# A change to a kernel

A Trainium2 kernel in raw Bass. Each change is traced through the code before it is run; then its result is given, and at the end why.

## The inputs

From the reference program:

~~~python
D_MODEL = 1024
BATCH = 1
SEQ = 1024
DEPTH = 1
MIX_WIDTH = D_MODEL
HEAD_DIM = 64
ATTN_WIDTH = MIX_WIDTH // 2
N_Q_HEADS = ATTN_WIDTH // HEAD_DIM
N_KV_HEADS = 2
KV_WIDTH = N_KV_HEADS * HEAD_DIM
TOK_WIDTH = MIX_WIDTH - ATTN_WIDTH
N_TOK_HEADS = TOK_WIDTH // HEAD_DIM
N_IN = ATTN_WIDTH + 2 * KV_WIDTH + 2 * TOK_WIDTH
CHUNK = 128
Q_BLOCK = 128
GRID_W = 64
ROPE_THETA = 10000.0
D_FF = 2816
CONV_W = 3
N_MOD = 6
EPS = 1e-6
SSM_D_INNER = D_MODEL
SSM_HEAD_DIM = 64
SSM_HEADS = SSM_D_INNER // SSM_HEAD_DIM
SSM_GROUPS = 4
SSM_STATE = 128
SSM_CONV = 4
SSM_CHUNK = 128
SSM_CONV_DIM = SSM_D_INNER + 2 * SSM_GROUPS * SSM_STATE
ATT_D = D_MODEL
ATT_HEAD_DIM = 64
ATT_HEADS = ATT_D // ATT_HEAD_DIM
ATT_BLOCK = 128
RMS_EPS = 1e-6
IN_SPLITS = (SSM_D_INNER, SSM_CONV_DIM, SSM_HEADS, ATT_D, ATT_D, ATT_D, ATT_HEADS, ATT_D, D_MODEL, D_MODEL)
IN_COLS = SSM_D_INNER + SSM_CONV_DIM + SSM_HEADS + 4 * ATT_D + ATT_HEADS + 2 * D_MODEL
_drawn_inputs = setup_inputs
def setup_inputs(seed=0):
    out = dict(first_inputs(seed))
    for name, value in second_inputs(seed + 1).items():
        if name != "x":
            out[name + "_2"] = value
    return out
def setup_inputs(seed=0):
    import zlib
    import numpy as np
    out = dict(_drawn_inputs(seed))
    spreads = {}
    factors = {'b_ada': 2.739,
     'g_norm1': 3.273,
     'g_q': 8.0,
     'g_k': 8.0,
     'g_tok_v': 6.277,
     'b_s': 8.0,
     'g_attn_out': 3.711,
     'g_tok_out': 4.104,
     'g_norm2': 3.174,
     'b_conv': 8.0,
     'conv_b_2': 2.815}
    for name, (base, spread) in spreads.items():
        noise = np.random.default_rng([zlib.crc32(name.encode()), seed]).standard_normal(out[name].shape)
        drawn = base * np.exp(spread * noise) if base else spread * noise
        out[name] = __import__('jax').numpy.asarray(drawn.astype(out[name].dtype))
    for name, factor in factors.items():
        out[name] = (out[name] * factor).astype(out[name].dtype)
    return out
~~~

## The kernel

This version passes the check below. Parts that the changes do not touch are left out, as marked.

~~~python
from contextlib import ExitStack
import numpy as np
import concourse.bass as bass
from concourse import mybir
F32 = mybir.dt.float32
F32R = mybir.dt.float32r
ACT = mybir.ActivationFunctionType
ALU = mybir.AluOpType
AX = mybir.AxisListType.X
T = 1024
KT = 8
NFF = 22
EPS = 1e-6
NEG = -1.0e30
# ... lines 15 to 23 left out
def plan():
    s = [("a", m, k) for m in (1, 0) for k in range(KT)]
    later = [("a", m, k) for m in (2, 4, 3, 5) for k in range(KT)]
# ... lines 27 to 33 stand in the diff
    f0 = 0
    s += [("w", "up", 0), ("w", "up", NFF)]
# ... lines 36 to 52 left out
class Queues:
    ENG = ("pe", "act", "dve", "pool", "sp")
    def __init__(self, nc, ctx):
        self.q = {e: [] for e in self.ENG}
        self.sem = {e: ctx.enter_context(nc.semaphore("done_" + e)) for e in self.ENG if e != "sp"}
        self.n = {e: 0 for e in self.sem}
        self.seen = {e: {} for e in self.ENG}
# ... lines 60 to 62 left out
        for i in range(self.ndma):
            self.sem["d%d" % i] = ctx.enter_context(nc.semaphore("dma%d" % i))
    def wait(self, eng, toks):
        for s, v in sorted(toks, key=lambda t: -t[1]):
            if self.seen[eng].get(s, 0) < v:
                self.seen[eng][s] = v
                sem = self.sem[s]
                self.q[eng].append(lambda e, sem=sem, v=v: e.wait_ge(sem, v))
    def op(self, eng, fn, toks=(), inc=True):
        self.wait(eng, toks)
        if not inc:
            self.q[eng].append(fn)
            return None
        self.n[eng] += 1
        sem = self.sem[eng]
        self.q[eng].append(lambda e: fn(e).then_inc(sem, 1))
        return (eng, self.n[eng])
    def pe(self, fn, toks=(), inc=True):
        return self.op("pe", fn, toks, inc)
    def act(self, fn, toks=()):
        return self.op("act", fn, toks)
    def dve(self, fn, toks=()):
        return self.op("dve", fn, toks)
    def pool(self, fn, toks=()):
        return self.op("pool", fn, toks)
    def dma(self, out, in_, toks=()):
        i = self.di % self.ndma
        self.di += 1
        if self.dn[i]:
            self.wait("sp", [("d%d" % i, self.dn[i])])
        self.wait("sp", toks)
        self.dn[i] += 16
        sem = self.sem["d%d" % i]
        self.q["sp"].append(lambda e: e.dma_start(out, in_).then_inc(sem, 16))
        return ("d%d" % i, self.dn[i])
    def sofar(self):
        return [(e, n) for e, n in self.n.items() if n]
def v3(ap, n=128):
    return ap.rearrange("p (c n) -> p c n", n=n)
class Kernel:
# ... lines 103 to 111 left out
        self.ht = at("ht", 16 * 1024, F32R, 36 * kb)
# ... lines 113 to 124 left out
        self.col = small("col", 128)
# ... lines 126 to 130 left out
        self.dec = small("dec", 128)
        self.sm = small("sm", 128)
        self.sm_i = 0
        self.sm_read = [[] for _ in range(8)]
        self.c_id, self.c_one, self.c_bd, self.c_perm, self.c_last, self.c_mask, self.mask01 = (
            self.cst[:, 128 * i:128 * i + 128] for i in range(7))
        self.ps = [nc.alloc_psum_tensor("ps%d" % i, [128, 1024], F32) for i in range(4)]
        self.made = [[] for _ in range(8)]
        self.taken = [[] for _ in range(8)]
        self.hready = [[[] for _ in range(8)] for _ in range(2)]
        self.hused = []
# ... lines 142 to 151 left out
        self.stored = {}
        self.mods = {}
    def w(self, i, n=1):
        return self.wf[:, i * 1024:(i + n) * 1024]
    def wrr(self, i, n=1):
        return self.wr[:, i * 1024:(i + n) * 1024]
    def p(self, name, j=0, n=1):
        o = POFF[name] + j
        return self.par[:, o:o + n]
    def hth(self, k):
        return self.ht[:, k * 1024:(k + 1) * 1024]
    def htl(self, k):
        return self.ht[:, (8 + k) * 1024:(9 + k) * 1024]
    def htlf(self, k):
        return self.htf[:, (8 + k) * 1024:(9 + k) * 1024]
    def mod(self, m, j):
        return self.col[:, 8 + 8 * m + j:9 + 8 * m + j]
    def full(self, pair):
        return self.made[2 * pair] + self.made[2 * pair + 1]
# ... lines 171 to 188 left out
        src = self.raw[:, s * 1024:(s + 1) * 1024]
# ... lines 190 to 222 left out
        last = later[-1] if later else len(self.plan) - 1
# ... lines 224 to 227 left out
        ps = self.ps[3][:, 512:520]
# ... lines 229 to 234 left out
        t2 = k.dve(lambda e: e.tensor_tensor(o, ps, self.p("b_ada", 8 * m, 8), ALU.add),
                   [t] + self.c)
        self.taken[7] = [t2]
        self.mods[m] = [t2]
    def fetch(self, key, count=2):
        if self.cur != key:
            i = self.wlist[self.wi]
            assert self.plan[i][1:] == key, (self.plan[i], key)
            self.ahead(i, count)
            self.wi += 1
            self.cur, self.cur_i = key, i
        return self.slot_of[self.cur_i]
    def two(self, key_a, pair_a, key_b, pair_b, first=KT):
        sa, sb = self.fetch(key_a, 1), self.fetch(key_b, 1)
        gens = [self.dense(key, pair, halves=(h,), slot=s)
                for h in (0, 1) for key, pair, s in ((key_a, pair_a, sa), (key_b, pair_b, sb))]
        if first < KT:
            for g in gens:
                for _ in range(first):
                    next(g)
        for a, b in (gens[0:2], gens[2:4]):
            for _ in zip(a, b):
                pass
    def dense(self, key, pair, kt=KT, n0=0, nk=None, x=None, halves=(0, 1), bank=None,
              slot=None):
        k = self.k
        s = self.fetch(key) if slot is None else slot
        nk = nk or kt
        ht = x is None
        if ht:
            x = [(self.hth(j), self.htl(j), (self.hready[0][j], self.hready[1][j]))
                 for j in range(8)]
        for h in halves:
            b = 2 * pair + (h if bank is None else bank)
            out = self.ps[pair][:, (b % 2) * 512:(b % 2 + 1) * 512]
            for j in range(kt):
                w0 = s * 2048 + n0 + j * (1024 // nk)
                wh = self.hl[:, w0:w0 + 128]
                wl = self.hl[:, w0 + 1024:w0 + 1152]
                xh, xl, xr = x[j]
                for q, (a, m) in enumerate(((wh, xh), (wh, xl), (wl, xh))):
                    last = j == kt - 1 and q == 2
                    t = k.pe(lambda e, a=a, m=m, q=q, j=j, last=last, out=out, h=h: e.matmul(
                        out, a, m[:, h * 512:(h + 1) * 512], start=(j == 0 and q == 0), stop=last),
                        self.taken[b] + self.hl_parted[s] + xr[h] if q == 0 else (), inc=last)
                if j < kt - 1:
                    yield
            self.made[b] = [t]
# ... lines 283 to 287 left out
    def run(self, gen):
        for _ in gen:
            pass
# ... lines 291 to 300 left out
    def split(self, src, ready, hi, lo, free, h, eng="dve"):
        k = self.k
        c = slice(h * 512, (h + 1) * 512)
        t1 = k.act(lambda e: e.activation(hi[:, c], src[:, c], ACT.Copy), ready + free)
# ... lines 305 to 317 stand in the diff
        for h in (0, 1):
            b = 2 * pair + h
            x = self.w(y_i)[:, h * 512:(h + 1) * 512]
            t = k.pe(lambda e, x=x, h=h: e.matmul(self.ps[pair][:, h * 512:(h + 1) * 512], mat, x,
                                                  start=True, stop=True),
# ... lines 323 to 338 stand in the diff
    def small(self):
# ... lines 340 to 351 stand in the diff
    def spread(self, r, i, ready, ncol, tmp_i, tmp_free, pair):
        k = self.k
        n = 128 // ncol
        tc = k.dve(lambda e: e.tensor_copy(
            self.w(tmp_i).rearrange("p (c n) -> p c n", n=n),
            r.unsqueeze(2).broadcast_to([128, 8 * ncol, n])), [ready] + tmp_free)
        self.sm_read[i] = [tc]
        for h in (0, 1):
            b = 2 * pair + h
            for c in range(4 * h, 4 * h + 4):
                t = k.pe(lambda e, c=c: e.matmul(
                    self.ps[pair][:, c * 128:(c + 1) * 128],
                    self.w(tmp_i)[:, c * 128:(c + 1) * 128], self.c_id, start=True, stop=True),
                    self.c + [tc] + self.taken[b], inc=(c % 4 == 3))
            self.made[b] = [t]
        return t
    def rnorm(self, tiles, ready, ncol, scale, eps_col, tmp_i, tmp_free, pair):
        self.sums(tiles, ready, ncol, pair)
        r, i, t = self.rsqrt(pair, ncol, scale, eps_col)
        return self.spread(r, i, t, ncol, tmp_i, tmp_free, pair)
    def keep(self, pair, r_i, free):
        t = self.k.act(lambda e: e.activation(self.w(r_i), self.ps[pair][:, :], ACT.Copy),
# ... lines 374 to 397 stand in the diff
            b = 2 * pair + h
            for c in range(4 * h, 4 * h + 4):
# ... lines 400 to 404 left out
    def stack_v(self, pair, tiles, free):
        k = self.k
        ps = v3(self.ps[pair][:, :])
        ta, td = [], []
# ... lines 409 to 422 left out
    def stack(self, src, ready, hi, lo, free, scale=1.0, twice=False):
        k = self.k
        ta, td = [], []
# ... lines 426 to 445 left out
        loads = [k.dma(self.par[:, :], d["par"]), k.dma(self.cst[:, :], d["cst"]),
                 k.dma(self.bsb[:, :], d["bsb"])]
        self.xt, self.early = [], []
# ... lines 449 to 455 left out
        self.eps, self.eps64, self.onev = (self.rcol[:, j:j + 1] for j in range(3))
        t1 = k.pool(lambda e: e.memset(self.eps, EPS))
        t2 = k.pool(lambda e: e.memset(self.eps64, 64.0 * EPS))
# ... lines 459 to 463 left out
    def norm1(self):
        k = self.k
        acc, adds = [], {}
# ... lines 467 to 472 left out
        rt = self.keep(0, 12, [])
        while self.np < 16:
            self.process()
        a = self.col[:, 64:72]
        ta = k.dve(lambda e: e.scalar_tensor_tensor(
            out=a, in0=self.col[:, 16:24], scalar=1.0, in1=self.p("g1", 0, 8), op0=ALU.add,
            op1=ALU.mult), self.mods[1] + self.c)
# ... lines 480 to 494 stand in the diff
        old = k.sofar()
        tab = [k.dma(self.w(COS), d["rope"][0], old), k.dma(self.w(SIN), d["rope"][1], old)]
        yfree, sfree = {0: old, 1: old}, {0: old, 1: old}
        self.f22 = old
        self.rot_used, self.ready = [], {}
# ... lines 500 to 619 left out
        for n in range(14):
# ... lines 621 to 628 left out
            next(t)
            tails.append(t)
# ... lines 631 to 637 stand in the diff
        A["n"] += len(steps)
        n = len(steps)
        def sc(s):
# ... lines 641 to 646 left out
            full = []
# ... lines 648 to 755 left out
        for s in range(-2, n + 2):
# ... lines 757 to 761 left out
            if late is not None and s + 2 >= n:
                for _ in range(5):
                    next(late, None)
            if 0 <= s < n:
                turn(s)
            if s + 2 < n:
# ... lines 768 to 827 stand in the diff
                                     tm.get(n - 2, last))
            tm[n] = acc
        self.xsum = acc
    def ffn(self):
        k = self.k
        old = k.sofar()
        a = self.col[:, 64:72]
        ta = k.dve(lambda e: e.scalar_tensor_tensor(
            out=a, in0=self.col[:, 40:48], scalar=1.0, in1=self.p("g2", 0, 8), op0=ALU.add,
# ... lines 837 to 850 stand in the diff
        tfree = [entry, entry]
        def conv(n, pair, i, free):
            x, ps = self.w(i), self.ps[pair]
            w0, w1, w2 = (self.p("wc", 44 * j + n) for j in range(3))
            t1 = k.act(lambda e: e.activation(x, ps[:, :], ACT.Identity, bias=self.p("bc", n),
                                              scale=w1), self.full(pair) + free)
            t2 = k.dve(lambda e: e.scalar_tensor_tensor(
                out=x[:, 1:T], in0=ps[:, 0:T - 1], scalar=w0, in1=x[:, 1:T], op0=ALU.mult,
                op1=ALU.add), self.full(pair) + [t1])
            t3 = k.dve(lambda e: e.scalar_tensor_tensor(
                out=x[:, 0:T - 1], in0=ps[:, 1:T], scalar=w2, in1=x[:, 0:T - 1], op0=ALU.mult,
                op1=ALU.add), [t2])
            self.took(pair, t1, t2, t3)
            return t3
# ... lines 865 to 884 left out
        acc1, acc2, tm1, tm2 = entry, entry, {}, {}
        for g, n in enumerate(FG):
# ... lines 887 to 890 left out
            for j in range(8):
# ... lines 892 to 903 left out
                if g == len(FG) - 1:
# ... lines 905 to 909 left out
                    acc2, _ = self.square_add(xr, [t], self.p("gf", j), j == 0, 23, acc2,
# ... lines 911 to 915 left out
        self.xsum, self.xgsum = acc1, acc2
    def norms2(self):
        k, d = self.k, self.d
        old = k.sofar()
# ... lines 920 to 963 stand in the diff
        te = k.act(lambda e: e.activation(E[r, :], E[r, :], ACT.Ln, bias=self.onev[r, :],
                                          scale=1.0), [t] + self.c)
        an = self.rcol[:, 3:4]
        ta = k.act(lambda e: e.activation(an[0:16, :], self.p("rowa")[0:16, :], ACT.Exp), self.c)
        m1 = k.pool(lambda e: e.memset(RW, 0.0), old)
        m2 = k.pool(lambda e: e.memset(ONE, 1.0), old)
        t1 = k.dve(lambda e: e.scalar_tensor_tensor(
            out=RW[0:16, :], in0=Y[0:16, :], scalar=0.0, in1=E[0:16, :], op0=ALU.max,
            op1=ALU.add), [m1, ty, te])
        t2 = k.dve(lambda e: e.scalar_tensor_tensor(
            out=A[32:48, :], in0=Y[32:48, :], scalar=0.0, in1=E[32:48, :], op0=ALU.min,
            op1=ALU.subtract), [ty, te, ta0])
# ... lines 976 to 978 left out
        for c in range(8):
            cc = slice(c * 128, (c + 1) * 128)
            sc.append(k.dve(lambda e, cc=cc: e.tensor_tensor_scan(
# ... lines 982 to 987 stand in the diff
        tm = self.keep(2, 23, old)
        self.tm, self.tmt = v3(self.w(23)), [tm]
        t = k.pe(lambda e: e.matmul(self.ps[2][:, 0:128], self.c_last, self.tm[:, :, 32:48],
                                    start=True, stop=True), [tm] + self.taken[4] + self.c)
        t1 = k.act(lambda e: e.activation(self.dec[:, :], self.ps[2][:, 0:128], ACT.Exp), [t])
        t2 = k.dve(lambda e: e.tensor_tensor(
            self.end[:, :].rearrange("p (c h) -> p c h", h=16),
            self.ps[2][:, 0:128].rearrange("p (c h) -> p c h", h=16), self.tm[:, :, 32:48],
            ALU.subtract), [t1, t, tm])
# ... lines 997 to 1002 stand in the diff
        t = k.act(lambda e: e.activation(x, self.ps[pair][:, :], ACT.Tanh, scale=0.5),
                  self.full(pair) + free())
        self.took(pair, t)
        t2 = k.pool(lambda e: e.tensor_scalar(x, x, 0.5, 0.5, ALU.mult, ALU.add), [t])
        self.stored[name, j] = k.dma(store[j], x, [t2])
# ... lines 1008 to 1014 stand in the diff
        def conv(n, pair, i, free):
            x, ps = w(i), self.ps[pair]
            tap = [self.p("wc2", 16 * j + n) for j in range(4)]
            t = k.act(lambda e: e.activation(x, ps[:, :], ACT.Identity, bias=self.p("bc2", n),
                                             scale=tap[3]), self.full(pair) + free)
            ts = [t]
            for s in (1, 2, 3):
                t = k.dve(lambda e, s=s, x=x: e.scalar_tensor_tensor(
                    out=x[:, s:T], in0=ps[:, 0:T - s], scalar=tap[3 - s], in1=x[:, s:T],
                    op0=ALU.mult, op1=ALU.add), self.full(pair) + [t])
                ts.append(t)
            self.took(pair, *ts)
            return k.act(lambda e: e.activation(x, x, ACT.Silu), [t])
# ... lines 1028 to 1037 left out
        def rows_of(hd, i, free):
            return k.dma(w(i), d["rows"][hd:hd + 1, :].partition_broadcast(128), free + self.rows)
        DT = (12, 13, 21, 19)
        last = {x: old for x in ("x0", "x1", "B", "C", "cb", "Bt", "xdt", "xde", "prev", "d0", "d1",
# ... lines 1042 to 1047 stand in the diff
            a = slice(64 * (q % 2), 64 * (q % 2) + 64)
            t = k.act(lambda e: e.activation(e_t[a, :], x[a, :], ACT.Exp),
                      [rows[q]] + last["e%d" % (q // 2)])
            ts = [k.dve(lambda e, c=c: e.tensor_scalar(
                x[:, c * 128:(c + 1) * 128], x[:, c * 128:(c + 1) * 128],
                self.tm[:, c, 32 + hd:33 + hd], 0.0, ALU.subtract, ALU.min),
                [t, rows[q]] + self.tmt) for c in range(8)]
            t2 = k.act(lambda e: e.activation(x, x, ACT.Exp), ts[-1:])
            return t, t2
        def load_rows(g, q, free):
            rows[q] = rows_of(4 * g + q, DT[q], free)
# ... lines 1059 to 1103 left out
            self.took(2 + pr, *tx[-2:])
        def run_with(gen, side, at):
# ... lines 1106 to 1122 stand in the diff
            dec.append(decay(g, 2))
            turn_x(1, tx1, g, tx, te)
            self.run(self.dense(("C", g), 1))
            tC = conv(12 + g, 1, 3, last["C"])
# ... lines 1127 to 1223 left out
            side = norm(g, ty, zt)
        for _ in side:
            pass
# ... lines 1227 to 1233 stand in the diff
            return v3(a, 256), v3(r[:, 2048:4096], 256), v3(a.bitcast(F32), 256)
        ready = {}
        state = {"z": old, "o": old, "eight": old}
        def keys(p):
            yield from self.dense(("k", p), 1)
            ts = self.stack(self.ps[1], self.full(1), (2, 4), (3, 5),
                            A.get(("scores", A["n"] - 1), old), 1.0, True)
            self.took(1, *ts)
            ready["k"] = ts
# ... lines 1243 to 1271 left out
        late = keys(0)
        for p in range(8):
# ... lines 1274 to 1283 left out
            self.run(self.dense(("v", p), 3))
            t = self.keep(3, 8, state["eight"])
# ... lines 1286 to 1292 stand in the diff
                           lambda h: 20 + h % 2, fb, 2, self.after_fillers(late))
            t = k.dve(lambda e: e.scalar_tensor_tensor(out=w(22), in0=w(22), scalar=0.5, in1=w(23),
                                                       op0=ALU.mult, op1=ALU.mult),
                      A["out", 2 * p] + A["out", 2 * p + 1] + state["zt"])
            state["z"] = [t]
            self.stored["ya", p] = k.dma(d["ya"][p], w(22), [t])
            state["o"] = [self.stored["ya", p]]
    def after_fillers(self, gen):
        while self.fillers:
            self.fill(1)
# ... lines 1303 to 1319 stand in the diff
        for n in range(8):
# ... lines 1321 to 1333 stand in the diff
            kept["m1", n] = k.dma(d["m1"][n], w(g), [t])
        hfree = self.hused
        done = {}
        for n in range(8):
            pair = 2 + n % 2
            g, m = 20 + n % 2, 22 + n % 2
            tg = k.dma(w(g), d["ga"][n], done[n - 2] if n >= 2 else [kept["m1", 6 + n]])
            tm = k.dma(w(m), d["m1"][n], [kept["m1", n]] + (done[n - 2] if n >= 2 else old))
# ... lines 1342 to 1347 left out
            for h in (0, 1):
                self.hready[h][n] = self.split(w(m), [t], self.hth(n), self.htl(n), hfree, h)
                done[n] = done[n] + self.hready[h][n]
        yused = self.lastx
        free = yused + done[6] + done[7]
        acc, tm = free, {}
# ... lines 1354 to 1360 stand in the diff
            t = k.act(lambda e, n=n, pair=pair: e.activation(w(n), self.ps[pair][:, :], ACT.Copy),
                      self.full(pair) + yused)
            self.took(pair, t)
            acc, sq[n] = self.square_add(w(n), [t], 1.0, n == 0, 22, acc, 20 + n % 2,
# ... lines 1365 to 1375 left out
def build_program(nc, wst, xT, cst, par, bsb, rope, wsT, out, scratch, phases, stage=99, dbg=None):
    with ExitStack() as ctx:
# ... lines 1378 to 1385 left out
        k.wait("sp", [("d%d" % i, v) for i, v in enumerate(k.dn) if v])
# ... lines 1387 to 1396 left out
        def _(e):
# ... lines 1398 to 1400 left out
        def _(e):
# ... lines 1402 to 1404 left out
        def _(e):
            for f in k.q["sp"]:
# ... lines 1407 to 1413 stand in the diff
           w_out, g_norm2, w_up, w_conv, b_conv, w_down, g_final, pre_norm_g_2, w_in_2, conv_w_2,
           conv_b_2, dt_bias_2, a_log_2, d_skip_2, ssm_norm_g_2, fgate_b_2, w_branch_ssm_2,
           w_branch_att_2, w_out_2, post_norm_g_2):
    f = np.float32
    def cols(v):
        return np.ascontiguousarray(np.asarray(v).reshape(-1, 128).T)
    wmap = {"in": w_in[0], "out": w_out[0], "up": w_up[0], "bs": w_branch_ssm_2[0],
# ... lines 1421 to 1426 left out
        wmap[name] = wi2[:, o:o + width]
        o += width
    dtf = np.zeros((1024, 128), f)
# ... lines 1430 to 1433 left out
    wst = np.empty((len(s), 128, 1024), f)
    f0 = [sum(FG[:g]) for g in range(len(FG))]
    for i, (kind, name, n) in enumerate(s):
        if kind == "a":
            wst[i] = w_ada[0][n * 128:(n + 1) * 128, name * 1024:(name + 1) * 1024]
        elif name.startswith("down"):
            g = int(name[4:])
            nf = FG[g]
            w = 1024 // nf
# ... lines 1443 to 1450 stand in the diff
    put("c", cols(c[0]))
    put("b_ada", cols(b_ada[0]))
# ... lines 1453 to 1519 left out
~~~

## The check

Each version is built for the chip and then run in the instruction-level simulator with its race detector on. The run must end, and the outputs must be finite and agree with the reference within bounds. A version can fail by a data race, a semaphore race, a deadlock, NaN or inf, wrong values, a read of memory that it has not written, or a refusal by the build. The simulator fills memory that was never written with NaN and refuses most reads of bytes that still belong to an earlier tile.

## Change 1, to the kernel above

~~~diff
--- before.py
+++ after.py
@@ -27,7 +27,7 @@
     first = [("w", "in", n) for n in range(14)]
     for n, b in enumerate(first):
         s.append(b)
-        if n >= 1:
+        if n >= 3:
             s += [later.pop(0) for _ in range(min(3, len(later)))]
     s += later
     s += [("w", "out", n) for n in range(8)]
@@ -305,13 +305,13 @@
         t2 = k.op(eng, lambda e: e.tensor_tensor(lo[:, c], src[:, c], hi[:, c].bitcast(F32),
                                                  ALU.subtract), ready + [t1] + free)
         return [t1, t2]
-    def square_add(self, x, ready, scale, first, acc_i, acc, tmp_i, tmp_free):
+    def square_add(self, x, ready, scale, first, acc_i, acc, tmp_i, tmp_free, eng="dve"):
         k, a, t = self.k, self.w(acc_i), self.w(tmp_i)
         if first:
             t1 = k.act(lambda e: e.activation(a, x, ACT.Square, scale=scale), ready + acc)
             return [t1], [t1]
         t1 = k.act(lambda e: e.activation(t, x, ACT.Square, scale=scale), ready + tmp_free)
-        t2 = k.dve(lambda e: e.tensor_tensor(a, a, t, ALU.add), acc + [t1])
+        t2 = k.op(eng, lambda e: e.tensor_tensor(a, a, t, ALU.add), acc + [t1])
         return [t2], [t1]
     def times(self, mat, y_i, ready, pair):
         k = self.k
@@ -323,16 +323,16 @@
                      self.c + ready + self.taken[b])
             self.made[b] = [t]
         return t
-    def sums(self, tiles, ready, ncol, pair):
+    def sums(self, tiles, ready, ncol, pair, bank=0):
         k = self.k
         rhs = self.c_one[:, 0:1] if ncol == 1 else self.cst[:, 256:384:64]
-        b = 2 * pair
+        b = 2 * pair + bank
         for c in range(8):
             for n, i in enumerate(tiles):
                 last = c == 7 and n == len(tiles) - 1
                 t = k.pe(lambda e, c=c, n=n, i=i: e.matmul(
-                    self.ps[pair][:, c * ncol:(c + 1) * ncol], self.w(i)[:, c * 128:(c + 1) * 128],
-                    rhs, start=(n == 0), stop=(n == len(tiles) - 1)),
+                    self.ps[pair][:, 512 * bank + c * ncol:512 * bank + (c + 1) * ncol],
+                    self.w(i)[:, c * 128:(c + 1) * 128], rhs, start=(n == 0), stop=(n == len(tiles) - 1)),
                     self.c + ready + self.taken[b], inc=last)
         self.made[b] = [t]
         return t
@@ -340,12 +340,12 @@
         i = self.sm_i % 8
         self.sm_i += 1
         return self.sm[:, 16 * i:16 * i + 16], i
-    def rsqrt(self, pair, ncol, scale, eps_col):
-        k, b = self.k, 2 * pair
+    def rsqrt(self, pair, ncol, scale, eps_col, bank=0):
+        k, b = self.k, 2 * pair + bank
         r, i = self.small()
         r = r[:, 0:8 * ncol]
-        t = k.act(lambda e: e.activation(r, self.ps[pair][:, 0:8 * ncol], ACT.Sqrt, bias=eps_col,
-                                         scale=scale), self.made[b] + self.sm_read[i] + self.c)
+        ps = self.ps[pair][:, 512 * bank:512 * bank + 8 * ncol]
+        t = k.act(lambda e: e.activation(r, ps, ACT.Sqrt, bias=eps_col, scale=scale), self.made[b] + self.sm_read[i] + self.c)
         self.taken[b] = [t]
         t2 = k.dve(lambda e: e.reciprocal(r, r), [t])
         return r, i, t2
@@ -374,24 +374,37 @@
                        self.full(pair) + free)
         self.took(pair, t)
         return t
-    def norm_split(self, j, src, ready, g, r_i, rt, tmp_i, tmp_free, free, h, affine=None,
-                   eng="dve"):
-        k = self.k
-        c = slice(h * 512, (h + 1) * 512)
-        y, r = self.w(tmp_i), self.w(r_i)
-        if affine is None:
-            t = k.dve(lambda e: e.scalar_tensor_tensor(
-                out=y[:, c], in0=src[:, c], scalar=g, in1=r[:, c], op0=ALU.mult, op1=ALU.mult),
-                ready + [rt] + tmp_free + self.c)
-        else:
-            a, b, at = affine
-            t0 = k.dve(lambda e: e.tensor_tensor(y[:, c], src[:, c], r[:, c], ALU.mult),
-                       ready + [rt] + tmp_free)
-            t = k.act(lambda e: e.activation(y[:, c], y[:, c], ACT.Identity, bias=b, scale=a),
-                      [t0] + at)
-        parts = self.split(y, [t], self.hth(j), self.htl(j), free, h, eng)
-        self.hready[h][j] = parts
-        return parts
+    def norm_many(self, items, r_i, rt, tmps, tmp_free):
+        k, r, done, y_of = self.k, self.w(r_i), [], {}
+        for n in range(len(items) + 1):
+            if n < len(items):
+                j, h, src, ready, g, bias, free, eng = items[n]
+                c = slice(h * 512, (h + 1) * 512)
+                y = self.w(tmps[n % len(tmps)])
+                t = k.dve(lambda e, y=y, c=c, src=src, g=g: e.scalar_tensor_tensor(
+                    out=y[:, c], in0=src[:, c], scalar=g, in1=r[:, c], op0=ALU.mult,
+                    op1=ALU.mult), ready + [rt] + self.c +
+                    (done[n - len(tmps)] if n >= len(tmps) else tmp_free))
+                y_of[n] = (y, t)
+            if n > 0:
+                j, h, src, ready, g, bias, free, eng = items[n - 1]
+                y, t = y_of[n - 1]
+                if bias is None:
+                    parts = self.split(y, [t], self.hth(j), self.htl(j), free, h, eng)
+                else:
+                    c = slice(h * 512, (h + 1) * 512)
+                    hi, lo = self.hth(j), self.htl(j)
+                    t1 = k.act(lambda e, y=y, c=c, hi=hi, bias=bias: e.activation(
+                        hi[:, c], y[:, c], ACT.Identity, bias=bias, scale=1.0), [t] + free)
+                    t2 = k.dve(lambda e, y=y, c=c, hi=hi, lo=lo, bias=bias:
+                               e.scalar_tensor_tensor(
+                                   out=lo[:, c], in0=y[:, c], scalar=bias,
+                                   in1=hi[:, c].bitcast(F32), op0=ALU.add, op1=ALU.subtract),
+                               [t, t1] + free)
+                    parts = [t1, t2]
+                self.hready[h][j] = parts
+                done.append(parts)
+        return done
     def to_tokens(self, y_i, ready, pair):
         k, y = self.k, self.w(y_i)
         for h in (0, 1):
@@ -480,15 +493,9 @@
         self.load_to(18)
         free = self.mods[0] + self.mods[1]
         self.ahead(self.wlist[0] - 1)
-        tmp = {}
-        n = 0
-        for h in (0, 1):
-            for j in range(8):
-                tmp[n] = self.norm_split(j, self.w(j), self.xt[j], None, 12, rt, 13 + n % 4,
-                                         tmp.get(n - 4, []), free, h,
-                                         (a[:, j:j + 1], self.mod(0, j), [ta] + self.mods[0]),
-                                         "pool" if j % 2 else "dve")
-                n += 1
+        bt = self.mods[0] + [ta]
+        self.norm_many([(j, h, self.w(j), self.xt[j] + bt, a[:, j:j + 1], self.mod(0, j), free,
+                         "dve") for h in (0, 1) for j in range(8)], 12, rt, (13, 14, 15, 16), [])
     def project1(self):
         k, d = self.k, self.d
         COS, SIN = 14, 15
@@ -631,7 +638,7 @@
         while tails:
             step()
     def attention(self, A, heads, q_of, kk_of, v_of, P, pt_tile, out_of, causal, ready, fb_of=None,
-                  fb_ready=None, fill=0, late=None):
+                  fb_ready=None, fill=0, late=None, also=None):
         k = self.k
         steps = [(h, qt) for h in heads for qt in range(8)]
         g0 = A["n"]
@@ -768,60 +775,88 @@
                 soft(s + 2)
             if s >= 2 and s % 2 == 0:
                 back(s - 1)
+            if also is not None and s in also:
+                also[s]()
     def attend1(self):
+        k, d = self.k, self.d
         before = self.k.sofar()
         def pt_tile(u):
             a = self.ht[:, u * 4096:u * 4096 + 2048]
             return (v3(a, 256), v3(self.ht[:, u * 4096 + 2048:u * 4096 + 4096], 256),
                     v3(a.bitcast(F32), 256))
         A = self.A1 = {"n": 0, "before": before}
+        self.tok, self.att = {"acc": before}, {"acc": before}
+        def square_tok(j):
+            a, q = self.square_add(self.w(14 + j), [self.ready["tok", j]], 1.0, j == 0, 22,
+                                   self.tok["acc"], 23, self.tok["acc"], "pool")
+            self.tok["acc"] = a
+        def sum_tok():
+            self.sums([22], self.tok["acc"], 1, 3, 1)
+            self.tok["r"] = self.rsqrt(3, 1, 1.0 / 512, self.eps, 1)
+        def square_att(j):
+            a, q = self.square_add(self.htlf(4 + j), A["out", 2 * j] + A["out", 2 * j + 1], 1.0,
+                                   j == 0, 8, self.att["acc"] + A["scores", 31], 9,
+                                   self.att["acc"] + A["scores", 31], "pool")
+            self.att["acc"] = a
+        def tok_norm():
+            seen = A["scores", 63]
+            self.xl = [k.dma(self.w(j), d["xT"][j * 128:(j + 1) * 128, :], seen)
+                       for j in range(8)]
+            r, i, t = self.tok["r"]
+            self.spread(r, i, t, 1, 23, self.tok["acc"], 0)
+            rt = self.keep(0, 22, self.full(0) + self.tok["acc"])
+            for _ in range(5):
+                yield
+            free = A["product", 30]
+            done = self.norm_many([(j, h, self.w(14 + j), [self.ready["tok", j]],
+                                    self.p("gto", j), None, free, "pool")
+                                   for j in range(4) for h in (0, 1)], 22, rt, (12, 11),
+                                  seen + A["product", 15])
+            self.tok["done"] = [t for p in done for t in p]
+            yield
+        also = {4 + 4 * j: (lambda j=j: square_tok(j)) for j in range(4)}
+        also[22] = sum_tok
+        also.update({36 + 7 * j: (lambda j=j: square_att(j)) for j in range(3)})
         self.attention(A, range(8), lambda h: h, lambda h: (8, 9) if h < 4 else (10, 11),
                        lambda h: 12 + h // 4, [18, 19, 20, 21], pt_tile,
-                       lambda h: (self.htlf(4 + h // 2), before), False, self.ready)
+                       lambda h: (self.htlf(4 + h // 2), before), False, self.ready,
+                       late=tok_norm(), also=also)
     def mix_out1(self):
-        k, d = self.k, self.d
-        old = k.sofar()
-        xl = [k.dma(self.w(j), d["xT"][j * 128:(j + 1) * 128, :], old) for j in range(8)]
-        at = [self.A1["out", 2 * j] + self.A1["out", 2 * j + 1] for j in range(4)]
-        acc, acc2, tm, tm2 = old, old, {}, {}
-        for j in range(4):
-            acc, _ = self.square_add(self.htlf(4 + j), at[j], 1.0, j == 0, 18, acc, 20 + j % 2,
-                                     tm.get(j - 2, old))
-            tm[j] = acc
-        for j in range(4):
-            acc2, _ = self.square_add(self.w(14 + j), [self.ready["tok", j]], 1.0, j == 0, 19,
-                                      acc2, 10 + j % 2, tm2.get(j - 2, old))
-            tm2[j] = acc2
-        self.rnorm([18], acc, 1, 1.0 / 512, self.eps, 12, old, 0)
-        rt = self.keep(0, 23, old)
-        self.rnorm([19], acc2, 1, 1.0 / 512, self.eps, 13, old, 1)
-        rt2 = self.keep(1, 22, old)
-        tmp, n = {}, 0
-        for j in range(4):
-            for h in (0, 1):
-                tmp[n] = self.norm_split(j, self.htlf(4 + j), at[j], self.p("gao", j), 23, rt,
-                                         8 + n % 2, tmp.get(n - 2, old), old, h, None,
-                                         "pool" if h else "dve")
-                n += 1
-        gone = [x for i in range(n) for x in tmp[i]]
-        tmp, n = {}, 0
-        for h in (0, 1):
-            for j in range(4):
-                tmp[n] = self.norm_split(4 + j, self.w(14 + j), [self.ready["tok", j]],
-                                         self.p("gto", j), 22, rt2, 20 + n % 2,
-                                         tmp.get(n - 2, gone + old), gone, h, None,
-                                         "pool" if j % 2 else "dve")
-                n += 1
-        last = [x for i in range(n) for x in tmp[i]]
+        k, A, att = self.k, self.A1, self.att
+        at = [A["out", 2 * j] + A["out", 2 * j + 1] for j in range(4)]
+        acc, _ = self.square_add(self.htlf(7), at[3], 1.0, False, 8, att["acc"], 9, att["acc"])
+        sa = self.fetch(("out", 0), 1)
+        ga = [self.dense(("out", 0), 0, halves=(h,), slot=sa) for h in (0, 1)]
+        for g in ga:
+            for _ in range(4):
+                next(g)
+        self.sums([8], acc, 1, 2)
+        r, i, t = self.rsqrt(2, 1, 1.0 / 512, self.eps)
+        sb = self.fetch(("out", 1), 1)
+        gb = [self.dense(("out", 1), 1, halves=(h,), slot=sb) for h in (0, 1)]
+        for g in gb:
+            for _ in range(4):
+                next(g)
+        self.spread(r, i, t, 1, 9, acc, 2)
+        rt = self.keep(2, 10, A["scores", 63])
+        done = self.norm_many([(4 + j, h, self.htlf(4 + j), at[j], self.p("gao", j), None,
+                                A["product", 31], "pool" if j % 2 else "dve")
+                               for h in (0, 1) for j in range(4)], 10, rt, (23, 8),
+                              self.tok["done"] + self.made[5] + acc + [t])
+        for a, b in ((ga[0], gb[0]), (ga[1], gb[1])):
+            for _ in zip(a, b):
+                pass
+        last = [t for p in done for t in p] + self.tok["done"] + A["turned", 62] + A["turned", 63]
         acc, tm = last, {}
         self.x = [None] * 8
         for n in range(8):
             pair = n % 4
-            self.run(self.dense(("out", n), pair))
+            if n >= 2:
+                self.run(self.dense(("out", n), pair))
             x = self.w(n)
             t = k.dve(lambda e, x=x, n=n, pair=pair: e.scalar_tensor_tensor(
                 out=x, in0=self.ps[pair][:, :], scalar=self.mod(2, n), in1=x, op0=ALU.mult,
-                op1=ALU.add), self.full(pair) + [xl[n]] + self.mods[2])
+                op1=ALU.add), self.full(pair) + [self.xl[n]] + self.mods[2])
             self.took(pair, t)
             self.x[n] = t
             acc, _ = self.square_add(x, [t], 1.0, n == 0, 22, acc, 20 + n % 2,
@@ -837,14 +872,9 @@
             op1=ALU.mult), self.mods[4] + old)
         self.rnorm([22], self.xsum, 1, 1.0 / 1024, self.eps, 18, old, 0)
         rt = self.keep(0, 23, old)
-        tmp, n = {}, 0
-        for h in (0, 1):
-            for j in range(8):
-                tmp[n] = self.norm_split(j, self.w(j), [self.x[j]], None, 23, rt, 8 + n % 4,
-                                         tmp.get(n - 4, old), self.hused, h,
-                                         (a[:, j:j + 1], self.mod(3, j), [ta] + self.mods[3]),
-                                         "pool" if j % 2 else "dve")
-                n += 1
+        tmp = self.norm_many([(j, h, self.w(j), [self.x[j], ta] + self.mods[3], a[:, j:j + 1],
+                               self.mod(3, j), self.hused, "dve")
+                              for h in (0, 1) for j in range(8)], 23, rt, (8, 9, 10, 11), old)
         entry = k.sofar()
         gfree = [entry] * 5
         gparts = [None] * 5
@@ -920,44 +950,45 @@
         self.sums([22], self.xsum, 1, 0)
         self.sums([23], self.xgsum, 1, 1)
         ra, ia, ta = self.rsqrt(0, 1, 1.0 / 1024, self.eps)
-        self.spread(ra, ia, ta, 1, 10, old, 0)
-        r1t = self.keep(0, 8, old)
         q, iq = self.small()
         q = q[:, 0:8]
         t = k.dve(lambda e: e.tensor_tensor(q, self.ps[1][:, 0:8], ra, ALU.mult),
                   self.made[2] + [ta] + self.sm_read[iq])
         self.taken[2] = [t]
         t = k.dve(lambda e: e.tensor_tensor(q, q, ra, ALU.mult), [t])
-        self.sm_read[ia] = self.sm_read[ia] + [t]
         t = k.act(lambda e: e.activation(q, q, ACT.Sqrt, bias=self.eps, scale=1.0 / 1024), [t])
-        tq = k.dve(lambda e: e.reciprocal(q, q), [t])
+        t = k.dve(lambda e: e.reciprocal(q, q), [t])
+        tq = k.dve(lambda e: e.tensor_tensor(q, q, ra, ALU.mult), [t])
+        gg = self.col[:, 72:80]
+        tg = k.dve(lambda e: e.tensor_tensor(gg, self.p("gf", 0, 8), self.p("gpre", 0, 8),
+                                             ALU.mult), self.c)
         self.spread(q, iq, tq, 1, 15, old, 1)
         r2t = self.keep(1, 9, old)
-        r1 = self.w(8)
-        tmp, n = {}, 0
+        self.spread(ra, ia, ta, 1, 10, old, 0)
+        self.sm_read[ia] = self.sm_read[ia] + [tq]
+        r1t = self.keep(0, 8, old)
+        done = self.norm_many([(j, h, self.w(j), [self.x[j], tg], gg[:, j:j + 1], None,
+                                self.hused, "dve") for h in (0, 1) for j in range(8)],
+                              9, r2t, (11, 12, 13, 14), old)
         for h in (0, 1):
             c = slice(h * 512, (h + 1) * 512)
             for j in range(8):
-                x = self.w(j)
-                t = k.dve(lambda e, x=x, j=j, c=c: e.scalar_tensor_tensor(
-                    out=x[:, c], in0=x[:, c], scalar=self.p("gf", j), in1=r1[:, c], op0=ALU.mult,
-                    op1=ALU.mult), old + [r1t])
-                tmp[n] = self.norm_split(j, x, [t], self.p("gpre", j), 9, r2t, 11 + n % 4,
-                                         tmp.get(n - 4, old), self.hused, h, None,
-                                         "pool" if j % 2 else "dve")
-                n += 1
+                t = k.pool(lambda e, j=j, c=c: e.tensor_tensor(
+                    self.w(j)[:, c], self.w(j)[:, c], self.w(8)[:, c], ALU.mult),
+                    done[8 * h + j] + [r1t])
                 if h == 1:
-                    self.stored["xres", j] = k.dma(d["xres"][j], x, tmp[j] + [t])
+                    self.stored["xres", j] = k.dma(d["xres"][j], self.w(j), [t])
+        self.two(("dtf", 0), 2, ("xs", 0), 0)
     def rates(self):
         k, d = self.k, self.d
         old = k.sofar()
-        self.run(self.dense(("dtf", 0), 2))
         Y, A, E, RW, ONE = (self.w(i) for i in (16, 17, 18, 19, 20))
         r = slice(0, 64)
         ty = k.act(lambda e: e.activation(Y[r, :], self.ps[2][r, :], ACT.Identity,
                                           bias=self.p("rowb")[r, :], scale=1.0),
                    self.full(2) + old)
         self.took(2, ty)
+        yield
         t = k.act(lambda e: e.activation(A[r, :], Y[r, :], ACT.Abs), [ty] + old)
         ta0 = t
         t = k.act(lambda e: e.activation(E[r, :], A[r, :], ACT.Exp, scale=-1.0), [t] + old)
@@ -982,6 +1013,7 @@
                 RW[32:48, cc], ONE[0:16, cc], A[0:16, cc], 0.0, ALU.mult, ALU.add), [m1, m2, t3]))
         t4 = k.dve(lambda e: e.tensor_tensor_scan(
             RW[64:80, :], ONE[32:48, :], A[32:48, :], 0.0, ALU.mult, ALU.add), [m1, m2, t2])
+        yield
         self.rows = [k.dma(d["rows"][0:16], RW[32:48, :], sc),
                      k.dma(d["rows"][16:32], RW[64:80, :], [t4])]
         self.to_tokens(19, [t1, t4] + sc, 2)
@@ -997,6 +1029,7 @@
         self.taken[4] = [t1, t2]
         self.endt = [k.act(lambda e: e.activation(self.end[:, :], self.end[:, :], ACT.Exp), [t2])]
         self.dect = [t1]
+        yield
     def sigmoid_tile(self, name, j, store, pair, i, free, freed):
         k, x = self.k, self.w(i)
         yield from self.dense((name, j), pair)
@@ -1008,7 +1041,8 @@
         freed[0] = [self.stored[name, j]]
     def ssm(self):
         k, d, w = self.k, self.d, self.w
-        old = k.sofar() + self.rows
+        old = k.sofar()
+        stored = [[self.stored["xres", j]] for j in range(8)]
         decv = self.dec[:, :].rearrange("p (c h) -> p c h", h=16)
         endv = self.end[:, :].rearrange("p (c h) -> p c h", h=16)
         xdt, xde, prev = (v3(w(i, 2), 256) for i in (6, 8, 10))
@@ -1042,6 +1076,10 @@
                                  "d2", "d3", "e0", "e1", "y15", "y16", "z17", "z18")}
         gate_free = [old]
         rows = {}
+        for x, tiles in (("x0", (0,)), ("x1", (1,)), ("B", (2,)), ("C", (3,)), ("cb", (4,)),
+                         ("Bt", (5,)), ("xdt", (6, 7))):
+            for i in tiles:
+                last[x] = last[x] + stored[i]
         def decay(g, q):
             hd = 4 * g + q
             x, e_t = w(DT[q]), w((14, 22)[q // 2])
@@ -1106,17 +1144,31 @@
             for n, _ in enumerate(gen):
                 if n in at:
                     next(side, None)
-        side = iter(())
-        for q in range(4):
-            load_rows(0, q, old)
+        side = self.rates()
         for g in range(4):
-            run_with(self.dense(("xs", 2 * g), 0), side, (0, 6, 12, 14))
-            tx0 = conv(2 * g, 0, 0, last["x0"])
-            dec = [decay(g, 0)]
-            self.run(self.dense(("xs", 2 * g + 1), 1))
-            tx1 = conv(2 * g + 1, 1, 1, last["x1"])
-            dec.append(decay(g, 1))
-            self.run(self.dense(("B", g), 0))
+            if g == 0:
+                next(side)
+                tx0 = conv(0, 0, 0, last["x0"])
+                next(side)
+                self.run(self.dense(("xs", 1), 1))
+                tx1 = conv(1, 1, 1, last["x1"])
+                self.run(self.dense(("B", 0), 0))
+                next(side)
+                late = k.sofar() + self.rows
+                for x in ("d3", "y15", "y16", "z17", "z18"):
+                    last[x] = late
+                gate_free[0] = late
+                for q in range(4):
+                    load_rows(0, q, late if q == 3 else old)
+                dec = [decay(0, 0), decay(0, 1)]
+            else:
+                run_with(self.dense(("xs", 2 * g), 0), side, (0, 6, 12, 14))
+                tx0 = conv(2 * g, 0, 0, last["x0"])
+                dec = [decay(g, 0)]
+                self.run(self.dense(("xs", 2 * g + 1), 1))
+                tx1 = conv(2 * g + 1, 1, 1, last["x1"])
+                dec.append(decay(g, 1))
+                self.run(self.dense(("B", g), 0))
             tx, te = [], []
             turn_x(0, tx0, g, tx, te)
             tB = conv(8 + g, 0, 2, last["B"])
@@ -1227,7 +1279,7 @@
     def attend2(self):
         k, d, w = self.k, self.d, self.w
         old = k.sofar() + list(self.stored.values())
-        A = {"n": 0, "before": old}
+        A = self.A2 = {"n": 0, "before": old}
         def pt_tile(u):
             r = self.wrr(12 + 4 * u, 4)
             a = r[:, 0:2048]
@@ -1286,7 +1338,7 @@
             tt = self.to_tokens(8, [t], 2)
             ready["v"] = self.stack_v(2, (6, 7), A.get(("product", A["n"] // 2 - 1), old))
             self.fillers = [silu_z(p, state["z"]), gate(p, [tt])]
-            late = keys(p + 1) if p < 7 else None
+            late = keys(p + 1) if p < 7 else self.load_ys()
             self.attention(A, (2 * p, 2 * p + 1), lambda h: h % 2,
                            lambda h: (2 + 2 * (h % 2), 3 + 2 * (h % 2)), lambda h: 6 + h % 2,
                            [9, 10, 11], pt_tile, lambda h: (w(22), state["o"]), True, ready,
@@ -1303,17 +1355,29 @@
             yield
         if gen is not None:
             yield from gen
+    def load_ys(self):
+        k, w = self.k, self.w
+        seen = self.A2["scores", self.A2["n"] - 1]
+        self.sp, loads = {}, {}
+        for j in range(6):
+            loads[j] = k.dma(w(j), self.d["ys"][j], seen + [self.stored["ys", j]])
+        for _ in range(2):
+            yield
+        free = self.hused
+        for j in range(8):
+            for h in (0, 1):
+                self.hready[h][j] = self.split(w(j % 6), [loads[j]], self.hth(j), self.htl(j),
+                                               free, h, "pool" if h else "dve")
+            self.sp[j] = self.hready[0][j] + self.hready[1][j]
+            if j < 2:
+                loads[6 + j] = k.dma(w(j), self.d["ys"][6 + j],
+                                     self.sp[j] + [self.stored["ys", 6 + j]])
+            yield
     def last(self):
         k, d, w = self.k, self.d, self.w
         kept = self.stored
         old = k.sofar() + list(kept.values())
-        sp, n = {}, 0
-        for j in range(8):
-            t = k.dma(w(16 + j % 4), d["ys"][j], sp.get(j - 4, old))
-            for h in (0, 1):
-                self.hready[h][j] = self.split(w(16 + j % 4), [t], self.hth(j), self.htl(j), old,
-                                               h, "pool" if h else "dve")
-            sp[j] = self.hready[0][j] + self.hready[1][j]
+        spall = [t for j in range(8) for t in self.sp[j]]
         x = []
         ys = {}
         ms = {}
@@ -1321,13 +1385,16 @@
             pair = n % 2
             g, i = 20 + n % 2, 18 + n % 2
             tg = k.dma(w(g), d["gs"][n], [kept["m1", n - 2]] if n >= 2 else old)
-            ty = k.dma(w(i), d["ya"][n], ys.get(n - 2, sp[6 + n % 2]))
+            ty = k.dma(w(i), d["ya"][n], ys.get(n - 2, old))
             hi, lo = self.wrr(2 * n), self.wrr(2 * n + 1)
-            parts = tuple(self.split(w(i), [ty], hi, lo, old, h, "pool" if h else "dve")
+            parts = tuple(self.split(w(i), [ty], hi, lo, old + spall, h, "pool" if h else "dve")
                           for h in (0, 1))
             ys[n] = parts[0] + parts[1]
             x.append((hi, lo, parts))
-            self.run(self.dense(("bs", n), pair))
+            if n == 0:
+                self.two(("bs", 0), 0, ("bs", 1), 1)
+            elif n > 1:
+                self.run(self.dense(("bs", n), pair))
             t = k.dve(lambda e, g=g, pair=pair: e.tensor_tensor(w(g), self.ps[pair][:, :], w(g),
                                                                 ALU.mult), self.full(pair) + [tg])
             self.took(pair, t)
@@ -1354,7 +1421,9 @@
         sq = {}
         rs, ot = [], []
         for n in range(8):
-            rs.append(k.dma(w(8 + n), d["xres"][n], yused + [kept["xres", n]]))
+            t = k.dma(w(8 + n), d["xres"][n], yused + [kept["xres", n]])
+            rs.append(k.pool(lambda e, n=n: e.tensor_scalar(w(8 + n), w(8 + n), self.p("gf", n),
+                                                            0.0, ALU.mult, ALU.add), [t]))
         for n in range(8):
             pair = n % 4
             self.run(self.dense(("out2", n), pair))
@@ -1407,7 +1476,7 @@
                 f(e)
         return K
 PHASES = [Kernel.start, Kernel.norm1, Kernel.project1, Kernel.attend1, Kernel.mix_out1, Kernel.ffn,
-          Kernel.norms2, Kernel.rates, Kernel.ssm, Kernel.attend2, Kernel.last]
+          Kernel.norms2, Kernel.ssm, Kernel.attend2, Kernel.last]
 SCRATCH = {"xres": [8, 128, 1024], "rows": [32, 1024], "gs": [8, 128, 1024], "ga": [8, 128, 1024],
            "ys": [8, 128, 1024], "ya": [8, 128, 1024], "m1": [8, 128, 1024]}
 def layout(x, c, w_ada, b_ada, g_norm1, w_in, g_q, g_k, g_tok_v, w_s, b_s, g_attn_out, g_tok_out,
@@ -1443,8 +1512,10 @@
             blk = w_down[0][f0[g] * 128:(f0[g] + nf) * 128, n * w:(n + 1) * w]
             wst[i] = blk.reshape(nf, 128, w).transpose(1, 0, 2).reshape(128, 1024)
         else:
-            blk = wmap[name][:, n * 128:(n + 1) * 128]
-            wst[i] = blk.reshape(8, 128, 128).transpose(1, 0, 2).reshape(128, 1024)
+            blk = wmap[name][:, n * 128:(n + 1) * 128].reshape(8, 128, 128)
+            if name == "out":
+                blk = np.concatenate([blk[4:], blk[:4]])
+            wst[i] = blk.transpose(1, 0, 2).reshape(128, 1024)
     par = np.zeros((128, NPAR), f)
     def put(name, a):
         par[:, POFF[name]:POFF[name] + a.shape[1]] = a
~~~

### Trace

1. Hunks in order.
 - `plan`: ada pieces are interleaved from n = 3.
 - `square_add`: takes an engine.
 - `sums`/`rsqrt`: take a bank.
 - `norm_split` becomes `norm_many`, which sets `self.hready[h][j]`.
 - `norm1`: new call, temps 13..16.
 - `attention`: `also` callbacks.
 - `attend1`: token squares (22, 23), attention squares (8, 9), `tok_norm` as `late`, bank 7 sums, xT into tiles 0..7.
 - `mix_out1`: dense on "out" 0 and 1 begun early, attention norms into `hth(4..7)`/`htl(4..7)`.
 - `ffn`, `norms2`: `norm_many`, then `two` on dtf and xs 0.
 - `rates`: a generator driven from `ssm`.
 - `attend2`: `load_ys` as last `late`.
 - `last`: `spall`, `two` on bs 0/1, xres scaled on pool.
 - `layout`: "out" rows rotated by four blocks.

2. Plan. `later` holds 4*8 = 32 pieces. Trips n = 3..13 are 11, taking up to 3 each, so 33 slots for 32 pieces. Nothing is lost, and `s += later` adds an empty list.

3. `norm_many` rotation. Trip 0 writes y for item 0. Trip 1 writes y for item 1, then splits item 0. At trip n, `done` holds items 0..n-2, and the index asked for is n - len(tmps). With two temps that is n-2, which is present. With four it is older still. The last trip, n = len(items), only splits. Biased items: hi = y + bias on ACT, lo = (y + bias) - hi on DVE waiting on `[t, t1]`. The algebra agrees with the removed affine form. Closed.

4. `square_tok` at s = 4, 8, 12, 16. For j = 0 ACT writes tile 22. For j = 1 ACT writes 23 after `tok["acc"]`, and pool adds after `acc + [t1]`. Each next tmp write waits on the previous pool add. The attention names tiles 0..7, 8..13 and 18..21, so 22 and 23 are not among its printed arguments. The add on pool touches only SBUF. `sum_tok` uses bank 7, waits `self.taken[7]`, and `rsqrt` sets `taken[7]`. Whether attention has bank 7 open then lies in lines left out.

5. `square_att` at s = 36, 43, 50 needs outs up to head 5, whose steps end at 47. `back(47)` runs at s = 48, before the callback at 50. Tiles 8 and 9 serve heads 0..3, and scores 31 gates them. Closed as far as printed.

6. `tok_norm` timing. n = 64, so `late` advances at s = 62, 63, 64, 65, five times each. The five nexts at s = 62 issue the loads, spread, keep and consume the loop's five yields. Scores 63 was issued at s = 61. The sixth next, at s = 63, asks for `A["product", 30]`. `back(61)` ran at the end of s = 62, so the key should exist by then. It writes `hth(0..3)`, columns 0..4095 (pt tile 0), and `htl(0..3)`, columns 8192..12287. Product 31 should use pt tile 1, columns 4096..8191. Temps 12 and 11 wait on product 15 and scores 63. Consistent.

7. Weight rotation. `hth(0..3)` now holds token rows and `hth(4..7)` attention rows. `np.concatenate([blk[4:], blk[:4]])` puts the token rows first for "out" only. "out2" is another name and keeps its order. Values agree.

8. `mix_out1`, early dense. `ga = [self.dense(("out", 0), 0, halves=(h,), slot=sa) ...]`, then `for _ in range(4): next(g)`. The body of `dense` starts at the first `next`. There it evaluates
 `x = [(self.hth(j), self.htl(j), (self.hready[0][j], self.hready[1][j])) for j in range(8)]`.
 All eight j are fetched at once. For j = 0..3 these are the token parts from `tok_norm`, which is right. For j = 4..7 the entries are whatever `hready` holds now. Has anything refilled them? Among the printed assignments before this point only `norm1` does; the attention parts are not made yet.

9. Does the later store update the captured tuple? `norm_many` does `self.hready[h][j] = parts`. That rebinds the slot of the outer list; the tuple in x keeps the old inner list. The generator frame keeps x across yields. So when `zip(ga[0], gb[0])` resumes at j = 4, `xr[h]` is the old `norm1` token list, already reached long ago, and `wait` emits nothing for it.

10. Does another wait cover it? The matmul's waits are `self.taken[b] + self.hl_parted[s] + xr[h]`. `taken[0..3]` are not set between the first nexts and the zip, and were waited for at j = 0. `hl_parted[sa]` and `hl_parted[sb]` belong to slots fetched before the norms, and no fetch stands between the norms and the zip. The PE instructions before j = 4 are the spread's identity matmuls, which wait on `tc`, the DVE copy to tile 9. That is older than `keep`, and every norm waits on `rt` from `keep`. So PE has seen no token at or after any of the writes to `hth(4..7)`.

11. By hand: PE queue after the spread is ga[0] j = 4, q = 0, reading `hth(4)` columns 0..511. ACT has still to do `keep(2, 10, ...)`, which itself waits for the spread, then DVE writes y, then ACT writes `hth(4)` half 0. The engines run independent streams and meet only at semaphores. PE therefore reads `hth(4)` while, or before, ACT writes it, and `htl(4)` likewise against its DVE write. gb has the same fault, as do halves 1. The bytes hold old finite data (PT of product 31, attention output), so an unordered access comes before any NaN.

12. Remaining places. `ffn` and `norms2` call `dense` after `norm_many`, so x is captured fresh. `two` on bs 0/1 in `last` begins after `load_ys` has filled all eight `hready`, but it needs no hready change midway. `load_ys` has 20 nexts available for 2 + 8 yields, and any remainder is drained only if lines left out do so. `rates` yields three times, and `ssm` calls `next(side)` three times before using `self.rows`; the tail is advanced by `run_with` only if that is called with it. In `norms2`, `self.sm_read[ia] + [tq]` follows the spread that resets it. None of these comes earlier than step 11.

13. Weighing. The stale capture in `mix_out1` is on every schedule: nothing orders the j = 4..7 matmuls of ("out", 0) and ("out", 1) with the ACT, DVE and pool writes of `hth(4..7)`/`htl(4..7)`. Wrong values would follow too, but the race detector should meet the unordered read and write first. The bank 7 use in attention is only a possibility. The forecast is a data race.

Verdict before the run: it fails with a data race (chance of passing: 4 in 100).

### Result

The version read memory that it had not written, or went out of bounds.

~~~text
RuntimeError: Attempt to read data for sbuf tensor ht_51 (id: 8) accessed memory that's potentially conflicting with
  - htf_52 (line 109, 
~~~

## Trying a fix

Steps 8 to 11 found this. The refused `ht_51` read fits PE's `htl(4)` operand, still holding attention output written through `htlf(4)`, hence `htf_52`, before the cut. Repair: look up `hready` at each j inside `dense`, which also covers every caller of `two`.

~~~diff
--- before.py
+++ after.py
@@ -263,6 +263,5 @@
         ht = x is None
         if ht:
-            x = [(self.hth(j), self.htl(j), (self.hready[0][j], self.hready[1][j]))
-                 for j in range(8)]
+            x = [(self.hth(j), self.htl(j), None) for j in range(8)]
         for h in halves:
             b = 2 * pair + (h if bank is None else bank)
@@ -273,4 +272,6 @@
                 wl = self.hl[:, w0 + 1024:w0 + 1152]
                 xh, xl, xr = x[j]
+                if ht:
+                    xr = (self.hready[0][j], self.hready[1][j])
                 for q, (a, m) in enumerate(((wh, xh), (wh, xl), (wl, xh))):
                     last = j == kt - 1 and q == 2
~~~

Resumed at j = 4, both generators now find the attention parts in `hready`, so PE waits for the ACT and the DVE or pool writes. Those tokens come from instructions already queued, so no waiting cycle arises. Hidden risks remain: bank 7 during attention, the end of `dense` under `zip`, and the left-out users of tiles in `ssm` and `last`. A pass is likelier than not. Chance of passing: 84 in 100.

The patched version passed the check.

The run confirms that looking up `self.hready` at each j clears the refusal and leaves no other failure that the check finds; the patched version was not run on a chip. The patch cures the fault: PE gains the wait it lacked. The early j = 0 to 3 of ("out", 0) and ("out", 1) and the rest of the change stay. The two hunks were tested only together.

## Why change 1 failed

The rule is that a readiness token whose write no other wait covers must be looked up after that write has been queued; rebinding an outer list slot does not reach a tuple already captured. It comes from the order of the Python code. The refusal comes from the stated check: most reads of bytes still belonging to an earlier tile are refused. Before the change `mix_out1` called `dense` only after every `norm_split`. A chip could be harmed: the Trainium skill's architecture page says engines synchronise only through semaphores, so PE could multiply stale operands.

The trace in hindsight. Steps 8 to 11 found the cause. The wrong turn is the end of step 11: "The bytes hold old finite data (PT of product 31, attention output), so an unordered access comes before any NaN." It weighed only a race against NaN and left out a third outcome, the refusal of bytes still owned by another tile. The printed code points to it: `out_of` is `self.htlf(4 + h // 2)`, `htlf` slices `self.htf`, and `htl` slices `self.ht` over the same columns. The line that places `htf` is left out, but the message supports the overlap. Step 13 repeated the error by ranking the race detector first.

Step 12 speaks of a tail of `rates` still to be advanced. Its third `yield` is its last line, so no work remains after the third `next(side)`. Step 12 also gives `load_ys` 20 nexts. The printed call passes `self.after_fillers(late)`, which spends nexts on any remaining fillers first, so 20 is only an upper bound.

The bank 7 use, left as a possibility, stands unchanged in the patched version, which passed the check.

To carry over. When a generator is started before its operands are produced, check whether it captures the readiness lists at its first `next` or at each use. If the missing wait exposes bytes last written through another tensor name, weigh the simulator's ownership refusal beside the race.
